# A change to a kernel

A Trainium2 kernel in raw Bass. Each change is traced through the code before it is run; then its result is given, and at the end why.

## The inputs

From the reference program:

~~~python
D_MODEL = 1024
BATCH = 1
SEQ = 256
DEPTH = 2
PLE_DIM = 256
HEAD_DIM = 64
SB_WIDTH = D_MODEL // 4
SB_HEADS = SB_WIDTH // HEAD_DIM
MLA_WIDTH = D_MODEL // 2
MLA_HEADS = MLA_WIDTH // HEAD_DIM
MLA_NOPE_DIM = 64
MLA_ROPE_DIM = 32
MLA_V_DIM = HEAD_DIM
MLA_Q_RANK = 384
MLA_KV_RANK = 256
CONV_WIDTH = D_MODEL // 4
CONV_K = 3
MIX_WIDTH = SB_WIDTH + MLA_WIDTH + CONV_WIDTH
IN_SIZES = (SB_WIDTH, SB_WIDTH, SB_WIDTH,
            MLA_Q_RANK, MLA_KV_RANK, MLA_ROPE_DIM,
            CONV_WIDTH, CONV_WIDTH, CONV_WIDTH)
IN_WIDTH = sum(IN_SIZES)
D_FF = 2816
Q_BLOCK = 128
ROPE_BASE = 10000.0
EPS = 1e-6
NEG_INF = -1e30
GRID_W = 64
CTX_LEN = 256
N_MIXERS = 4
ROPE_THETA = 10000.0
NORM_EPS = 1e-6
NEG_INF_2 = -1e30
DA_HEADS = D_MODEL // (2 * HEAD_DIM)
DA_V_DIM = 2 * HEAD_DIM
SWA_HEADS = D_MODEL // HEAD_DIM
SWA_KV_HEADS = 4
SWA_WINDOW = 128
GA_HEADS = D_MODEL // HEAD_DIM
GA_KV_HEADS = 4
NA_HEADS = D_MODEL // HEAD_DIM
NA_ROWS = 8
NA_COLS = 16
N_GROUPS = 4
def setup_inputs(seed=0):
    out = dict(first_inputs(seed))
    for name, value in second_inputs(seed + 1).items():
        if name != "x":
            out[name + "_2"] = value
    return out
def setup_inputs(seed=0):
    import zlib
    import numpy as np
    out = dict(_drawn_inputs(seed))
    spreads = {}
    factors = {'g_mla_q': 6.288,
     'g_mla_kv': 4.125,
     'g_ffn2_post': 2.867,
     'g_ple_pre': 3.799,
     'mod_b_2': 4.044,
     'norm1_g_2': 8.0,
     'norm2_g_2': 8.0,
     'a_lam_2': 5.555,
     'a_subln_g_2': 8.0,
     'b_sink_2': 8.0,
     'moe_router_g_b_2': 8.0,
     'moe_router_e_b_2': 8.0,
     'final_g_2': 2.887}
    for name, (base, spread) in spreads.items():
        noise = np.random.default_rng([zlib.crc32(name.encode()), seed]).standard_normal(out[name].shape)
        drawn = base * np.exp(spread * noise) if base else spread * noise
        out[name] = jnp.asarray(drawn.astype(out[name].dtype))
    for name, factor in factors.items():
        out[name] = (out[name] * factor).astype(out[name].dtype)
    return out
~~~

## The kernel

This version passes the check below. Parts that the changes do not touch are left out, as marked.

~~~python
from contextlib import ExitStack
import numpy as np
import concourse.bass as bass
from concourse import mybir
F32 = mybir.dt.float32
I32 = mybir.dt.int32
ALU = mybir.AluOpType
ACT = mybir.ActivationFunctionType
AX = mybir.AxisListType.X
ENG = mybir.EngineType
P = 128
D = 1024
KT = D // P
# ... lines 14 to 20 left out
NE = 32
BLOCK = (32, 32)
LAM_INIT = 0.8 - 0.6
MAXROWS = 32 * NE + 2 * 2 * S
ARENA = 53200
BANK = 512
ROPE = slice(64, 96)
class Signal:
    def __init__(self, k, name, count, each=1):
        self.name, self.count, self.sem, self.each = name, count, count[0], each
        self.table, self.known = k.table, k.known
    def up(self, *what):
        self.count[1] += self.each
        self.table[(self.name,) + what] = self.count[1]
        return self.sem, self.each
    def at(self, *what):
        return self.sem, self.known[(self.name,) + what] if self.known else 1
# ... lines 38 to 41 left out
        return self.sem, self.n
SIGNALS = {
# ... lines 44 to 50 stand in the diff
    "act_moe": "moe_weighed", "act_rows": "xr_squared xr_out xr_root", "act_picked": "xs_squared xs_scaled xs_shift xs_out xs_row xs_root", "act_final": "final_squared final_root",
    "dve_setup": "setup_out_dve rope_step cols_out lam_step ready_eps ready_cs0", "dve_norm": "post_paired post_recip post_scaled added norm_recip h_ready",
    "dve_ffn": "raw_gate raw_up ffn_hid mod_out", "dve_mixer": "mx_dve", "dve_ple": "ple_p_out ple_scaled ple_done",
# ... lines 54 to 60 stand in the diff
arrive0 arrive1 arrive2 arrive3 arrive_uq arrive_ukv p_in mod_in0 mod_in1 zeroed
slot0 slot1 slot2 slot3 slot4 slot5 slot6 slot7 slot8 slot9 const3 gain_in sink_in router_in gathered0 gathered1 gathered2 gathered3 stored
""".split()
PICKED_BLOCKS = "picks x_picked x_out x_turned x_ready gated silu hidden h_turned h_ready down y_ready y_out".split()
ROW_BLOCKS = "picks x_picked x_out x_turned x_ready gated silu hidden h_turned h_ready down y_ready puts puts_turned puts_out half_put".split()
def common_constants():
# ... lines 67 to 69 left out
    return {"ident": np.eye(P), "ones": np.ones((P, P)), "sel": sel}
# ... lines 71 to 113 left out
    at, where = 0, {}
# ... lines 115 to 120 left out
class Kernel:
# ... lines 122 to 129 left out
        self.ps = stack.enter_context(nc.psum_tensor("ps", [P, 8, BANK], F32))
# ... lines 131 to 150 left out
    def first_memory(self):
# ... lines 152 to 154 left out
        self.eps, self.zero = self.take(1), self.take(2)
# ... lines 156 to 190 left out
        self.pt = self.arena[:, pt_at:pt_at + 8 * 3 * P].rearrange("p (a b) -> p a b", a=8)
# ... lines 192 to 198 stand in the diff
        self.g1 = [C[:, l * KT:(l + 1) * KT] for l in range(DEPTH)]
# ... lines 200 to 203 left out
        self.rows = [(self.rowst, [a[n].rearrange("l (k p) -> (l k) p", p=P) for n in GAINS]),
# ... lines 205 to 218 left out
        self.Q, self.K, self.V = (self.take(KT, 2 * S) for _ in range(3))
# ... lines 220 to 224 left out
        self.at = self.take(2, 4 * P)
        self.lnA = self.take(2, 2 * KT)
        self.st = self.take(4, 16)
# ... lines 228 to 239 left out
        at = (i * DEPTH + l) * KT
        return self.cols[:, at:at + KT]
    def gain_mla(self, l):
        at = P
        return self.cols[:, at + l * 3:at + l * 3 + 3], self.cols[:, at + 6 + l * 2:at + 6 + l * 2 + 2]
    def conv_w(self, l, i, j):
        at = P + 10 + (l * 3 + i) * 2 + j
        return self.cols[:, at:at + 1]
    def mod_col(self, l, which, k, s):
        at = l * 48 + which * 8 + k
# ... lines 250 to 297 left out
def pe_rows(k, name, src):
# ... lines 299 to 306 left out
    V, s = k.nc.vector, k.s
# ... lines 308 to 320 left out
    V, s = k.nc.vector, k.s
# ... lines 322 to 325 left out
    V, s = k.nc.vector, k.s
    prod = k.cq[:, 1, 0:2 * 64].rearrange("p (a b) -> p a b", a=2)
    lv = k.lt.rearrange("p (a t) b -> p a t b", t=2)
    step = s["lam_step"]
# ... lines 330 to 340 left out
def dve_rope_tables(k):
    V, s, t, R = k.nc.vector, k.s, k.rope_t, ROPE
    step = s["rope_step"]
# ... lines 344 to 370 left out
def pool_setup(k):
# ... lines 372 to 389 left out
        last = pe.matmul(k.ps[:, 0, 0:S], k.c["ones"], k.sq[:, t, :], start=(t == 0), stop=(t == 7))
    last.then_inc(*s["post_summed"].up(l, name))
def dve_post_norm(k, l, name, y, gain):
    V, s, r = k.nc.vector, k.s, k.rscale[:, 0:S]
# ... lines 394 to 428 left out
            pool.tensor_tensor(k.sq[:, t, :], k.X1[:, t, :], k.X1[:, t, :], ALU.mult).then_inc(*s["squares"].up(l, name, t))
        if t >= 2:
            pool.wait_ge(s["squares"].sem, s["squares"].n - (1 if t < KT else 0))
            pool.tensor_tensor(k.sq[:, 0, :], k.sq[:, 0, :], k.sq[:, t - 1, :], ALU.add).then_inc(*s["squares"].up(l, name, "added", t - 1))
# ... lines 433 to 457 left out
    V, s, r = k.nc.vector, k.s, k.rscale[:, S:2 * S]
# ... lines 459 to 583 left out
        last = pe.matmul(k.ps[32 * g:32 * g + 32, bank, :], k.cs[:, t, :], k.mslots[slot][:, t, :], start=(t % 2 == 0), stop=(t % 2 == 1),
                         tile_position=(0, 32 * g), skip_group_check=True)
# ... lines 586 to 590 left out
        last = pe.matmul(k.ps[:, bank, at + 2 * q:at + 2 * q + 2], row[:, q * P:(q + 1) * P], k.c["sel"], start=True, stop=True, skip_group_check=True)
    last.then_inc(*s["mod_turned"].up(l, m))
def dve_modulation_out(k, l, m, bank, at):
    V, s = k.nc.vector, k.s
    V.wait_ge(*s["mod_turned"].at(l, m))
    to = l * 48 + m * 4
# ... lines 597 to 624 left out
    V, s = k.nc.vector, k.s
# ... lines 626 to 655 left out
HALF_OF = {"q": 2, "k": 3, "cq": 0, "ckv": 1, "v": 2, "b": 3, "c": 0, "h": 1}
IN_AT = {"q": (0, S), "k": (S, S), "v": (2 * S, S), "cq": (768, 384), "ckv": (1152, 288), "b": (1440, S), "c": (1696, S), "h": (1952, S)}
def mixer_weight(k, name):
    half, n = HALF_OF[name], IN_AT[name][1]
# ... lines 660 to 672 left out
        at, n = IN_AT[name]
        sp.dma_start(mixer_weight(k, name), win[:, l * KT:(l + 1) * KT, at:at + n]).then_inc(*s[f"arrive{HALF_OF[name]}"].up("in", l, name))
    def load_out(i):
        half = (2, 3, 0, 1)[i]
# ... lines 677 to 698 left out
    rows = k.ybuf.rearrange("(n p) d -> p n d", p=P)
# ... lines 700 to 712 left out
    pe, s, c, ps, h = k.nc.tensor, k.s, k.c, k.ps, k.h
    done, on = s["mx_product"], s["mx_pe"]
# ... lines 715 to 734 left out
        last = product("cq", j, k.banks(4, 2, S)[:, j, :], k.hu)
# ... lines 736 to 742 left out
        last = pe.matmul(ps[ROPE, 7, 0:S], w[:, t, 256:288], h[:, t, :], start=(t == 0), stop=(t == KT - 1), tile_position=(0, 64), skip_group_check=True)
# ... lines 744 to 746 left out
        last = pe.matmul(ps[:, 5, 0:S], c["ones"], k.sq[:, t, :], start=(t == 0), stop=(t == 2), skip_group_check=True)
# ... lines 748 to 753 left out
        last = pe.matmul(ps[:, 2 + hd % 2, (hd // 2) * P:(hd // 2 + 1) * P], k.sbk[r, hd // 2, P:S], k.sbq[r, hd // 2, P:S],
                         start=True, stop=True, skip_group_check=True)
# ... lines 756 to 758 left out
        last = pe.matmul(ps[:, 6, 0:S], c["ones"], k.sq[:, 3 + t, :], start=(t == 0), stop=(t == 1), skip_group_check=True)
# ... lines 760 to 807 left out
    lg = k.sbl
# ... lines 809 to 833 left out
        at = 2 * (hd % 2) + hd // 2
        pe.matmul(ps[o, 3, (hd // 2) * S:(hd // 2 + 1) * S], k.sbv[:, 0, hd * 64:(hd + 1) * 64], az[:, at, 0:S], start=(hd // 2 == 0), stop=False, skip_group_check=True)
        last = pe.matmul(ps[o, 3, (hd // 2) * S + P:(hd // 2 + 1) * S], k.sbv[:, 1, hd * 64:(hd + 1) * 64], az[:, at, S:S + P],
                         start=False, stop=True, skip_group_check=True)
# ... lines 838 to 853 left out
        last = pe.matmul(ps[o, b, col + P:col + S], k.v[:, 1, hd * 64:(hd + 1) * 64], k.pt[:, hd, S:S + P], start=False, stop=True, skip_group_check=True)
# ... lines 855 to 868 left out
    act, s, ps = k.nc.scalar, k.s, k.ps
    up, on = s["mx_act"], s["mx_pe"]
# ... lines 871 to 890 left out
    act.activation(az, az, ACT.Exp, scale=-1.0).then_inc(*up.up())
    act.wait_ge(*up.last())
    act.activation(az, az, ACT.Ln, bias=1.0).then_inc(*up.up(l, "log"))
# ... lines 894 to 926 left out
    V, s, c, ps = k.nc.vector, k.s, k.c, k.ps
    up, on = s["mx_dve"], s["mx_pe"]
# ... lines 929 to 940 left out
    for t, gain, r, root in ((k.cq, gq, k.rscale[:, 0:S], "root_q"), (k.ckv, gkv, k.rscale[:, S:2 * S], "root_kv")):
# ... lines 942 to 946 left out
    z, az, lg = k.sbz, k.sba, k.sbl
# ... lines 948 to 959 left out
    R = ROPE
# ... lines 961 to 982 left out
    scale = float((64 + 32) ** -0.5)
# ... lines 984 to 989 left out
            V.scalar_tensor_tensor(sc, src, scale, mask.unsqueeze(1).broadcast_to([P, n, w]), ALU.mult, ALU.add).then_inc(*up.up(l, "scaled", g))
# ... lines 991 to 1023 left out
    pool.tensor_tensor(k.upad[:, :, 2:S + 2], k.cvc, k.cvh, ALU.mult).then_inc(*s["conv_u"].up(l))
# ... lines 1025 to 1032 left out
    rows = a["p"].rearrange("l a (t q) d -> q (l a t) d", q=P)
# ... lines 1034 to 1050 left out
    pe, s, ps = k.nc.tensor, k.s, k.ps
# ... lines 1052 to 1103 left out
    V, s = k.nc.vector, k.s
# ... lines 1105 to 1128 left out
def columns(w, at, n=512):
# ... lines 1130 to 1143 left out
    for st in streams:
        act.activation(r[:, st * S:(st + 1) * S], k.ps[:, 7, st * S:(st + 1) * S], ACT.Sqrt, scale=1.0 / D, bias=k.eps[:, 0:1]).then_inc(*s["t_root"].up(tag, st))
    for t in range(KT):
        for st in streams:
# ... lines 1148 to 1151 left out
    V, s = k.nc.vector, k.s
    gains = (k.g1 if which == 0 else k.g2)[l]
    r = k.at[:, 0, :]
    for st in streams:
        at = l * 48 + which * 8 + 8
        V.scalar_tensor_tensor(k.lnA[:, st, 0:KT], k.mod[:, at:at + 8, st], 1.0, gains, ALU.add, ALU.mult).then_inc(*s["t_gain"].up())
    V.wait_ge(*s["t_gain"].last())
    for st in streams:
# ... lines 1160 to 1163 left out
        for st in streams:
            c = slice(st * S, (st + 1) * S)
            V.scalar_tensor_tensor(k.h2[:, t, c], k.x[:, t, c], k.lnA[:, st, t:t + 1], r[:, c], ALU.mult, ALU.mult).then_inc(*s["t_normed"].up(tag, t, st))
def pe_project(k, tag, first, slots, ntok, tiles, dup=False, made=None, behind=None):
# ... lines 1168 to 1176 left out
    for j in range(tiles):
# ... lines 1178 to 1186 left out
        for o, m in halves:
            c0 = j * 64 if dup else (j % 4) * P
            for t in range(KT):
                if made is not None and j == 0:
                    pe.wait_ge(*made[t])
                last = pe.matmul(k.ps[o:o + m, j % 4, 0:ntok], w[:, t, c0:c0 + m], k.h2[:, t, 0:ntok], start=(t == 0), stop=(t == KT - 1),
                                 tile_position=(0, o), skip_group_check=True)
# ... lines 1194 to 1209 left out
    V, s = k.nc.vector, k.s
# ... lines 1211 to 1241 left out
    V, s = k.nc.vector, k.s
# ... lines 1243 to 1257 left out
    pe, s, ps = k.nc.tensor, k.s, k.ps
# ... lines 1259 to 1304 left out
    V, s, ps = k.nc.vector, k.s, k.ps
    N = len(items)
    step = s["sc_dve"]
# ... lines 1308 to 1331 left out
    act, s, ps = k.nc.scalar, k.s, k.ps
# ... lines 1333 to 1359 left out
    V, s, ps = k.nc.vector, k.s, k.ps
    N, l = len(items), 1
    step = s["sc_dve"]
# ... lines 1363 to 1389 left out
    act, s, ps = k.nc.scalar, k.s, k.ps
# ... lines 1391 to 1421 left out
    act.activation(k.ss, k.ss, ACT.Sqrt, scale=1.0 / P, bias=k.eps[:, 0:1]).then_inc(*s["o_root"].up())
# ... lines 1423 to 1427 left out
    V, s = k.nc.vector, k.s
# ... lines 1429 to 1446 left out
class Routing:
    def numbers(self, l):
        self.l, self.T = l, (2 * S, S)[l]
        self.nt, self.BL = self.T // P, BLOCK[l]
        self.G = P // self.BL
        self.W, self.F = D // self.G, 512 // self.G
    def choice_tiles(self):
        nt = self.nt
        self.lg = self.small(nt, 36)
# ... lines 1456 to 1458 left out
        self.before = self.small(nt, 32)
        self.nb, self.nbb, self.base, self.ibase = self.small(1), self.small(P), self.small(33), self.small(33).bitcast(I32)
        self.over = self.small(16)
        self.pos, self.dest = self.small(nt, 32), self.small(2, nt)
# ... lines 1463 to 1468 left out
    def small(self, *shape):
        n = int(np.prod(shape))
        v = self.V[:, self.at:self.at + n]
        self.at += n
        assert self.at <= self.end, self.at
        if len(shape) == 2:
            v = v.rearrange("p (a b) -> p a b", a=shape[0])
        if len(shape) == 3:
            v = v.rearrange("p (a b c) -> p a b c", a=shape[0], b=shape[1])
        return v
    def step(self, name, g, i, per):
        return self.n[name].sem, g * per + i + 1
class Picked(Routing):
    def __init__(self, k, l):
        self.numbers(l)
        V, K = k.Vflat, k.Kflat
        self.V, self.at, self.end = V, 0, 4096
        self.wr, self.bias = self.small(KT, 36), self.small(36)
        self.count_banks = (0, 1, 2)
        self.choice_tiles()
        self.idest, self.started = self.small(2, 4).bitcast(I32), self.small(len(PICKED_BLOCKS))
# ... lines 1490 to 1500 stand in the diff
        self.g2 = k.Kflat.rearrange("p (t d) -> p t d", t=4)
        self.n = {n: Signal(k, f"picked_{n}", [k.stack.enter_context(k.nc.semaphore(f"picked_{n}")), 0]) for n in PICKED_BLOCKS}
class Rows(Routing):
    def __init__(self, k, l):
        self.numbers(l)
        V = k.Vflat
        self.V, self.at, self.end = V, 1024, 4096
        self.xe, self.yb = V[:, 0:256], V[:, 512:768]
        self.xeT = V[:, 256:512].rearrange("p (k s) -> p k s", k=KT)
        self.sil, self.hb = V[:, 768:896], V[:, 896:1024]
        self.gates = V[:, 0:1024].rearrange("p (k c) -> p k c", k=KT)
        self.wr, self.bias = self.small(KT, 36), self.small(36)
        self.count_banks = (0, 1, 2)
        self.choice_tiles()
        self.started = self.small(len(ROW_BLOCKS))
        self.hT = self.small(4, 32)
        self.wp, self.wsh, self.wsum, self.bias2, self.zero = self.small(KT, 36), self.small(KT, 36), self.small(36), self.small(36), self.small(72)
        self.stairs, self.gain, self.cols = self.small(2, P), self.small(KT), self.small(2, KT)
        self.gate5 = self.small(256)
        self.ss, self.r = self.small(2, 2), self.small(2)
        self.at_pick, self.at_put = self.small(2, 2), self.small(2, 2)
        self.pick_parts, self.pick = self.small(2, 2, 32), self.small(2, 32)
        self.third(k, 264)
        at = k.at.rearrange("p a b -> p (a b)")
# ... lines 1525 to 1528 left out
def token_rows(k, t, u, n):
    return k.x[:, 4 * t + u:4 * t + u + n, S:2 * S]
def acc_bank(k, t, half):
    return k.ps[:, 4 + 2 * t + half, :].rearrange("p (u c) -> p u c", u=2)
def expert_slots(e):
    return ((2, 3, 4), (5, 0, 1), (6, 7, 9))[e % 3]
ROW_SLOTS = (2, 3, 4, 5, 7, 9, 6, 0, 1, 8)
def row_slots(e):
    return [ROW_SLOTS[(3 * e + i) % 10] for i in range(3)]
def act_router_load(k, m):
# ... lines 1539 to 1541 left out
    act.dma_start(m.bias[:, 0:4], a["moe_router_g_b_2"][l:l + 1, :].broadcast_to([P, 4])).then_inc(*s.up())
    act.dma_start(m.bias[:, 4:36], a["moe_router_e_b_2"][l:l + 1, :].broadcast_to([P, 32])).then_inc(*s.up(l))
def sp_expert_part(k, l, e, i):
# ... lines 1545 to 1548 left out
    if i < 2:
        src = w.rearrange("l e (p k) f -> p (l e) (k f)", p=P)[:, e + l * NE, :]
# ... lines 1551 to 1556 left out
def sp_experts_rows(k, m, first):
    sp, s, l = k.nc.sync, k.s, m.l
    for p in range(3 * NE):
        sp.wait_ge(*(first[ROW_SLOTS[p]] if p < 10 else s["moe_ended"].at(l, "expert", (p - 10) // 3)))
        sp_expert_part(k, l, p // 3, p % 3)
def sp_experts(k, m, first):
    sp, s, l = k.nc.sync, k.s, m.l
    for e in range(NE):
        if e >= 3:
            sp.wait_ge(*s["moe_ended"].at(l, "expert", e - 3))
# ... lines 1567 to 1569 left out
            sp_expert_part(k, l, e, i)
def pe_count(k, m):
# ... lines 1572 to 1577 stand in the diff
    pe.wait_ge(*s["r_dve"].at(l, "blocks"))
    pe.matmul(ps[:, b_base, 0:33], m.nbb[0:32, :], c["tri_e"][0:32, :], start=True, stop=True, skip_group_check=True).then_inc(*s["r_summed"].up(l))
def dve_first_of(k, m, vals, n, mx, eq, oh):
    V, r, nt = k.nc.vector, k.s["r_dve"], m.nt
# ... lines 1582 to 1591 left out
def dve_choice(k, m):
    V, s, ps, c, l, nt, BL = k.nc.vector, k.s, k.ps, k.c, m.l, m.nt, m.BL
    r = s["r_dve"]
    lg, eq, og, o1, o2, leg, O1, O2, A = m.lg, m.eq, m.og, m.o1, m.o2, m.leg, m.O1, m.O2, m.A
# ... lines 1596 to 1598 left out
    V.tensor_tensor(m.ge, lg[:, :, 0:4], m.mg.unsqueeze(2).broadcast_to([P, nt, 4]), ALU.subtract).then_inc(*r.up(l, "group"))
    ogb = og.unsqueeze(3).broadcast_to([P, nt, 4, 8])
    V.tensor_tensor(O1, lg[:, :, 4:36].rearrange("p t (g j) -> p t g j", g=4), ogb, ALU.mult).then_inc(*r.up())
# ... lines 1602 to 1619 left out
    V.wait_ge(*s["r_counted"].at(l))
    V.tensor_scalar(m.over[0:32, 0:15], c["multiples"][0:32, :], float(BL), ps[0:32, b_count, 0:1], ALU.mult, ALU.is_lt).then_inc(*r.up())
# ... lines 1622 to 1630 left out
    for i, chosen in ((0, F1), (1, F2)):
# ... lines 1632 to 1634 left out
        V.tensor_reduce(m.dest[:, i, :], A, AX, ALU.add).then_inc(*r.up())
    V.wait_ge(*r.last())
def dve_weights(k, m):
    V, s, l = k.nc.vector, k.s, m.l
# ... lines 1639 to 1646 left out
    V.reciprocal(m.w[:, 0, :], m.m1).then_inc(*r.up())
# ... lines 1648 to 1650 left out
def first_block(k, m, e, engine):
    nc, last = k.nc, MAXROWS // m.BL
    loaded = nc.values_load(m.ibase[0:1, e:e + 1], engines=(engine,), min_val=0, max_val=last, skip_runtime_bounds_check_because="sums of block counts")
    held = nc.alloc_registers(f"first_block{nc.next_id()}", engines=(engine,))
    nc.regs_alu(held, loaded, 0, op=ALU.max)
    return nc.snap(held, min_val=0, max_val=last)
def pe_project_picked(k, m, first, slots, src):
    pe, s, ps = k.nc.tensor, k.s, k.ps
    for j in range(KT):
# ... lines 1660 to 1667 left out
        last.then_inc(*s["out_tile"].up(0, j))
        if j == 1:
            pe_picked_factors(k, m)
        if j == 2:
# ... lines 1672 to 1683 stand in the diff
    pe.matmul(ps[:, 3, 0:72], k.c["ones"], m.wsum, start=True, stop=True, skip_group_check=True).then_inc(*s["xs_prepared"].up("bias"))
    for st in range(2):
        for half in range(2):
            pe.matmul(ps[:, 4 + 2 * st + half, :], k.c["ones"], m.shifts[:, st, 4 * half:4 * half + 4, :], start=True, stop=True,
                      skip_group_check=True).then_inc(*s["xs_prepared"].up(st, half))
def pe_token_sums(k, m, i):
# ... lines 1690 to 1695 left out
        last = pe.matmul(k.ps[:, 3, 144 + t:145 + t], k.sqb[:, i % 4, t * P:(t + 1) * P], k.c["ones"][:, 0:1], start=False, stop=(i == KT - 1), skip_group_check=True)
    last.then_inc(*s["xs_summed"].up(i))
# ... lines 1698 to 1710 stand in the diff
    act, s, ps = k.nc.scalar, k.s, k.ps
    for i in range(KT):
        act.wait_ge(*s["out_added"].at(0, i))
        if i >= 4:
            act.wait_ge(*s["xs_summed"].at(i - 4))
# ... lines 1716 to 1747 stand in the diff
        V.wait_ge(*s["out_tile"].at(0, j))
        for st in range(2):
# ... lines 1750 to 1754 left out
        if j == 1:
            V.wait_ge(*s["xs_prepared"].at("bias"))
            for st in range(2):
                last = V.tensor_tensor(m.bias2[:, st, :], k.ps[:, 3, 36 * st:36 * st + 36], m.bias, ALU.add)
            last.then_inc(*s["xs_step"].up("bias"))
def dve_picked_factors(k, m):
    V, s = k.nc.vector, k.s
    r = s["xs_step"]
    for st in range(2):
        V.scalar_tensor_tensor(m.gains[:, st, :], k.mod[:, 32:40, st], 1.0, k.g2[0], ALU.add, ALU.mult).then_inc(*r.up("gains"))
    V.wait_ge(*s["router_in"].at(0))
    for st in range(2):
        shift = k.mod[:, 24:32, st]
        V.tensor_tensor(m.wsh[:, st, :, :], m.wr, shift.unsqueeze(2).broadcast_to([P, KT, 36]), ALU.mult)
        V.tensor_tensor(m.shifts[:, st, :, :], k.c["ident"].unsqueeze(1).broadcast_to([P, KT, P]), shift.unsqueeze(2).broadcast_to([P, KT, P]), ALU.mult).then_inc(*r.up())
    V.wait_ge(*r.last())
# ... lines 1771 to 1796 stand in the diff
def dve_router_picked(k, m):
    V, s, ps = k.nc.vector, k.s, k.ps
    r = s["r_dve"]
# ... lines 1800 to 1809 stand in the diff
    V.wait_ge(*m.step("picks", g, 0, 3))
    V.tensor_tensor(m.pick_parts.rearrange("p i t c -> p (i t) c"), m.c["iota"][:, 0:32].unsqueeze(1).broadcast_to([P, 8, 32]),
# ... lines 1812 to 1817 left out
def pe_pick_rows(k, m):
    for t in range(4):
        for q in range(4):
            last = k.nc.tensor.matmul(k.ps[32 * q:32 * q + 32, 1, 0:256], m.pick[:, t, :], m.rows[:, t, 256 * q:256 * q + 256], start=(t == 0), stop=(t == 3),
                                      tile_position=(0, 32 * q), skip_group_check=True)
    last.then_inc(m.n["x_picked"].sem, 1)
def pe_experts_picked(k, m):
# ... lines 1825 to 1831 stand in the diff
    for e in range(NE):
        sl = expert_slots(e)
# ... lines 1834 to 1837 left out
        with pe.Fori(first_block(k, m, e, ENG.PE), first_block(k, m, e + 1, ENG.PE)) as g:
            pe.wait_ge(*m.step("x_ready", g, 1, 1))
            pe.wait_ge(*m.step("hidden", g, 0, 1))
            for wv, a in ((wg, 0), (wu, F)):
                for t in range(KT):
                    for q in range(4):
                        last = pe.matmul(ps[BL * q:BL * q + BL, 0, a:a + F], m.xeT[:, t, :], wv[:, t, F * q:F * q + F], start=(t == 0), stop=(t == KT - 1),
                                         tile_position=(0, BL * q), skip_group_check=True)
# ... lines 1846 to 1856 stand in the diff
            for f in range(4):
                for q in range(4):
                    last = pe.matmul(ps[BL * q:BL * q + BL, 3, 0:W], m.hT[:, f, :], wd[:, f, W * q:W * q + W], start=(f == 0), stop=(f == 3),
                                     tile_position=(0, BL * q), skip_group_check=True)
            last.then_inc(m.n["down"].sem, 1)
        pe.matmul(ps[0:32, 0, 511:512], k.c["ident"][:, 0:32], k.c["ident"][:, 0:1], start=True, stop=True, skip_group_check=True).then_inc(*s["moe_ended"].up(l, "expert", e))
def act_experts_picked(k, m):
    act, s, ps, l, BL, W = k.nc.scalar, k.s, k.ps, m.l, m.BL, m.W
    act.wait_ge(*s["r_dve"].at(l, "based"))
    act.wait_ge(*m.step("x_picked", 0, 1, 1))
    act.activation(m.xe, ps[:, 1, 0:256], ACT.Copy).then_inc(m.n["x_out"].sem, 1)
    for e in range(NE):
        with act.Fori(first_block(k, m, e, ENG.Activation), first_block(k, m, e + 1, ENG.Activation)) as g:
            act.wait_ge(*m.step("gated", g, 1, 1))
            act.wait_ge(*m.step("hidden", g, 0, 1))
# ... lines 1872 to 1883 stand in the diff
    V.tensor_copy(m.xeT.rearrange("p (h j) s -> p j h s", j=2), k.ps[:, 1, 256:512].rearrange("p (j h s) -> p j h s", j=2, h=4)).then_inc(m.n["x_ready"].sem, 1)
def dve_experts_picked(k, m):
    V, s, ps, l, F = k.nc.vector, k.s, k.ps, m.l, m.F
    r = s["r_dve"]
    V.wait_ge(*s["const3"].at(0))
    V.tensor_copy(m.at_pick, m.dest).then_inc(*r.up())
# ... lines 1890 to 1896 stand in the diff
        with V.Fori(first_block(k, m, e, ENG.DVE), first_block(k, m, e + 1, ENG.DVE)) as g:
# ... lines 1898 to 1914 stand in the diff
            pool.indirect_dma_start(home[:, t, :], None, k.ybuf, bass.IndirectOffsetOnAxis(ap=m.idest[:, i, t:t + 1], axis=0)).then_inc(*s[f"gathered{t}"].up(l, i))
def act_combine(k, m):
    act, s, l = k.nc.scalar, k.s, m.l
    act.wait_ge(*s["pool_ended"].at(l))
    for t in range(m.nt):
        act.wait_ge(*s[f"gathered{t}"].at(l, 1))
        act.activation(m.rows[:, t, :], m.rows[:, t, :], ACT.Copy, scale=m.w[:, 0, t:t + 1]).then_inc(*s["moe_weighed"].up(l, t))
def dve_combine(k, m):
    V, s, l, nt = k.nc.vector, k.s, m.l, m.nt
    V.wait_ge(*s["pool_ended"].at(l))
    for t in range(-1, nt):
        if t + 1 < nt:
            V.wait_ge(*s["moe_weighed"].at(l, t + 1))
            V.scalar_tensor_tensor(m.rows[:, t + 1, :], m.g2[:, t + 1, :], m.w[:, 1, t + 1:t + 2], m.rows[:, t + 1, :], ALU.mult, ALU.add).then_inc(*s["moe_combined"].up(l, t + 1))
        for n in (2 * t, 2 * t + 1) if t >= 0 else ():
            V.wait_ge(*s["moe_turned"].at(l, n))
# ... lines 1931 to 1935 left out
def pe_combine(k, m):
    pe, s, l = k.nc.tensor, k.s, m.l
    for n in range(2 * m.nt):
# ... lines 1939 to 1944 left out
        last.then_inc(*s["moe_turned"].up(l, n))
def pe_project_rows(k, m, first, slots, src):
    pe, s, ps = k.nc.tensor, k.s, k.ps
    for j in range(KT):
# ... lines 1949 to 1956 left out
        last.then_inc(*s["out_tile"].up(1, j))
# ... lines 1958 to 1973 left out
        last = pe.transpose(k.ps[:, 4 + 2 * t + i // 4, (i % 4) * P:(i % 4 + 1) * P], k.x[:, i, t * P:(t + 1) * P], k.c["ident"])
    last.then_inc(*s["xr_turned"].up(i))
def pe_row_factors(k, m):
# ... lines 1977 to 1981 left out
    for q in range(4):
        last = pe.matmul(ps[32 * q:32 * q + 32, 3, 128:384], k.c["ones"][:, 0:32], m.gates[:, 2 * q:2 * q + 2, :], start=True, stop=True,
                         tile_position=(0, 32 * q), skip_group_check=True)
# ... lines 1985 to 2025 left out
def dve_row_factors(k, m):
    V, s, c = k.nc.vector, k.s, m.c
    r = s["xr_step"]
    shift, scale, gate = (k.mod[:, 48 + 8 * i:56 + 8 * i, 0] for i in (3, 4, 5))
# ... lines 2030 to 2076 left out
def pe_pick(k, m, bank=1):
    for t in range(2):
        for q in range(4):
            rows = token_rows(k, t, 0, 4).rearrange("p u (r v c) -> p v c u r", v=4, c=2)[:, q, :, :, :]
            last = k.nc.tensor.matmul(k.ps[32 * q:32 * q + 32, bank, 0:256], m.pick[:, t, :], rows, start=(t == 0), stop=(t == 1),
                                      tile_position=(0, 32 * q), skip_group_check=True)
    last.then_inc(m.n["x_picked"].sem, 1)
def pe_turn_picked(k, m):
    for c in range(2):
        last = k.nc.tensor.transpose(k.ps[:, 1, 256 + c * P:256 + (c + 1) * P], m.xe[:, c * P:(c + 1) * P], k.c["ident"])
    last.then_inc(m.n["x_turned"].sem, 1)
def pe_put(k, m, second, stop=False):
    for q in range(4):
        R, t = slice(32 * q, 32 * q + 32), (q + second) % 2
        last = k.nc.tensor.matmul(acc_bank(k, t, q // 2)[:, q % 2, :], m.putT[R, t, :], m.yb[R, :], start=False, stop=stop,
                                  tile_position=(32 * q, 0), skip_group_check=True)
    return last
def pe_experts_rows(k, m):
    pe, s, ps, l, BL, W, F = k.nc.tensor, k.s, k.ps, m.l, m.BL, m.W, m.F
# ... lines 2096 to 2100 left out
    for e in range(NE):
# ... lines 2102 to 2106 left out
        with pe.Fori(first_block(k, m, e, ENG.PE), first_block(k, m, e + 1, ENG.PE)) as g:
            pe.wait_ge(*m.step("x_ready", g, 2, 2))
            pe.wait_ge(*m.step("hidden", g, 0, 1))
            for wv, a in ((wg, 0), (wu, F)):
                for t in range(KT):
                    for q in range(4):
                        last = pe.matmul(ps[BL * q:BL * q + BL, 0, a:a + F], m.xeT[:, t, :], wv[:, t, F * q:F * q + F], start=(t == 0), stop=(t == KT - 1),
                                         tile_position=(0, BL * q), skip_group_check=True)
# ... lines 2115 to 2134 left out
            for f in range(4):
                for q in range(4):
                    last = pe.matmul(ps[BL * q:BL * q + BL, 3, 0:W], m.hT[:, f, :], wd[:, f, W * q:W * q + W], start=(f == 0), stop=(f == 3),
                                     tile_position=(0, BL * q), skip_group_check=True)
            last.then_inc(m.n["down"].sem, 1)
        pe.matmul(ps[0:32, 0, 511:512], k.c["ident"][:, 0:32], k.c["ident"][:, 0:1], start=True, stop=True, skip_group_check=True).then_inc(*s["moe_ended"].up(l, "expert", e))
    total = first_block(k, m, NE, ENG.PE)
# ... lines 2142 to 2220 left out
def act_final(k):
    act, s = k.nc.scalar, k.s
    act.activation(k.lnA[:, 1, KT + 1:KT + 2], k.eps, ACT.Sqrt)
    act.wait_ge(*s["acc_done"].at())
    for t in range(2):
        act.activation(token_rows(k, t, 0, 4), acc_rows(k, t), ACT.Square, accum_out=k.ss[:, t:t + 1]).then_inc(*s["final_squared"].up(t))
        act.wait_ge(*s["final_squared"].last())
        act.activation(k.ss[:, t:t + 1], k.ss[:, t:t + 1], ACT.Sqrt, scale=1.0 / D, bias=k.eps[:, 0:1]).then_inc(*s["final_root"].up(t))
def dve_final(k, m):
# ... lines 2230 to 2232 left out
    for t in range(2):
        V.wait_ge(*s["final_root"].at(t))
        V.reciprocal(k.ss[:, t:t + 1], k.ss[:, t:t + 1]).then_inc(*step.up())
# ... lines 2236 to 2247 left out
def sp_program(k, ms, out):
# ... lines 2249 to 2257 left out
    sp.wait_ge(*s["zeroed"].at(1, D // 2))
# ... lines 2259 to 2262 left out
        sp_chunk(k, n, n, columns(w, 512 * n))
    w = a["a_w_o_2"][0]
# ... lines 2265 to 2271 stand in the diff
    sp_chunk(k, 10, 4, columns(w, D, S))
    sp_chunk(k, 11, 5, columns(w, D + S, S), s["moe_ended"].at(0, "expert", 31))
# ... lines 2274 to 2277 left out
    sp_experts_rows(k, ms[1], {2: s["pr_tile"].at("q1", 3), 3: s["pr_tile"].at("q1", 7), 4: s["pr_tile"].at("k1", 3), 5: s["v_tile"].at("v1", 3),
                               7: done, 9: done, 6: probs_read, 0: s["out_tile"].at(1, 3), 1: s["out_tile"].at(1, 7), 8: s["out_tile"].at(1, 7)})
# ... lines 2280 to 2365 left out
def dve_program(k, ms):
# ... lines 2367 to 2374 left out
    V.wait_ge(*s["zeroed"].at(1, D // 2))
# ... lines 2376 to 2397 left out
def pool_program(k, ms):
    pool, s = k.nc.gpsimd, k.s
    pool_setup(k)
    ready = first_x(k)
    for l in range(DEPTH):
        pool_prepare(k, l, "ffn0", ready)
        pool_prepare(k, l, "mix", added_before(k, l, "ffn0"))
        pool_mixer(k, l)
# ... lines 2406 to 2412 stand in the diff
        k = Kernel(nc, stack, totals, aps)
# ... lines 2414 to 2437 left out
~~~

## The check

Each version is built for the chip and then run in the instruction-level simulator with its race detector on. The run must end, and the outputs must be finite and agree with the reference within bounds. A version can fail by a data race, a semaphore race, a deadlock, NaN or inf, wrong values, a read of memory that it has not written, or a refusal by the build. The simulator fills memory that was never written with NaN and refuses most reads of bytes that still belong to an earlier tile.

## Change 1, to the kernel above

~~~diff
--- before.py
+++ after.py
@@ -44,7 +44,7 @@
     "pe_setup": "setup_turned cols_turned", "pe_norm": "post_summed norm_summed", "pe_gate_up": "ffn_gu", "pe_down": "ffn_down",
     "pe_mod": "mod_product mod_turned", "pe_mixer": "mx_product mx_pe", "pe_ple": "ple_product ple_p_turned", "pe_tokens": "t_summed",
     "pe_project": "pr_tile pr_rot", "pe_values": "v_tile", "pe_attend": "sc_done tw_turned av_done", "pe_out": "o_turned out_tile",
-    "pe_router": "r_logits r_turned r_rows_turned r_counted r_summed", "pe_moe": "moe_ended moe_turned", "pe_rows": "xr_turned xr_prepared acc_done", "pe_picked": "xs_prepared xs_summed xs_turned",
+    "pe_router": "r_logits r_turned r_rows_turned r_counted r_summed", "pe_moe": "moe_ended moe_turned", "pe_rows": "xr_turned xr_prepared acc_done", "pe_picked": "xs_prepared xs_summed xs_turned xs_shifted",
     "act_setup": "setup_out_act rope_sin cs_ready lam_exp", "act_norm": "post_squared post_root made norm_root", "act_ffn": "ffn_silu mod_row",
     "act_mixer": "mx_act", "act_ple": "ple_gated", "act_tokens": "t_squared t_root t_made", "act_project": "pr_copied", "act_values": "v_out_act",
     "act_attend": "sc_exp wt_act tw_act av_squared av_out_act", "act_out": "o_root o_out", "act_router": "r_act r_rows_out",
@@ -54,7 +54,7 @@
     "dve_tokens": "t_gain t_recip t_normed", "dve_project": "pr_cos pr_sin pr_out", "dve_values": "v_out_dve",
     "dve_attend": "sc_dve wt_dve tw_dve av_out_dve", "dve_out": "o_recip o_scaled out_added", "dve_router": "r_logits_out r_dve",
     "dve_moe": "moe_combined moe_added", "dve_rows": "xr_step", "dve_picked": "xs_step", "dve_final": "final_step",
-    "pool_setup": "zeros_set upad_zero", "pool_squares": "squares conv_u", "pool_moe": "rows_made pool_ended",
+    "pool_setup": "zeros_set upad_zero", "pool_squares": "squares conv_u", "pool_moe": "pool_ended",
 }
 LOADS = """
 const0 const1 const2 pos_in x_in ctx_in rows0 rows1 rows2 rows3 lam_in
@@ -192,7 +192,7 @@
         self.stat = self.take(4, 8)
         self.mslots = [self.arena[:, at:at + 8 * 512].rearrange("p (k f) -> p k f", k=KT) for at in (pt_at, v_at)]
         self.mrow = self.sq[:, 0:2, :].rearrange("p a b -> p (a b)")
-        self.ybuf = self.nc.dram_tensor("expert_out", [MAXROWS, D], F32).ap()
+        self.ybuf = self.nc.dram_tensor("expert_out", [MAXROWS + 2 * P, D], F32).ap()
         self.zeros = self.take(D // 2)
         self.y = self.hu
         C = self.cols2[:, 0, :]
@@ -1490,11 +1490,13 @@
         self.wp, self.wsum, self.bias2, self.zero = self.small(2, KT * 36).rearrange("p s (k e) -> p s k e", k=KT), self.small(72), self.small(2, 36), self.small(148)
         self.gains, self.r = self.small(2, KT), self.small(4)
         self.at_pick, self.pick_parts, self.pick = self.small(2, 4), self.small(2, 4, 32), self.small(4, 32)
-        self.xe, self.xeT, self.yb = self.small(256), self.small(KT, 32), self.small(256)
+        self.xe, self.xeT = self.small(256), self.small(KT, 32)
         self.sil, self.hb, self.hT = self.small(P), self.small(P), self.small(4, 32)
         self.third(k, 32)
         self.shifts = K[:, 0:2048].rearrange("p (s k c) -> p s k c", s=2, k=KT)
-        self.scaled = K[:, 2048:3072].rearrange("p (i c) -> p i c", i=2)
+        self.scaled = [K[:, at:at + 512] for at in (2048, 2560, 0, 512, 1024, 1536, 1024, 1536)]
+        self.root, self.rootT = K[:, 3648:3776], K[:, 3776:3904]
+        self.yring = k.at.rearrange("p a b -> p (a b)")
         self.wsh = K[:, 3072:3648].rearrange("p (s k e) -> p s k e", s=2, k=KT)
         self.shift_rows = k.pad[:, 2048:4096].rearrange("p (s d) -> p s d", s=2)
         self.rows = k.hflat.rearrange("p (t d) -> p t d", t=4)
@@ -1572,6 +1574,8 @@
     pe, s, ps, c, l, nt = k.nc.tensor, k.s, k.ps, k.c, m.l, m.nt
     b_ranks, b_count, b_base = m.count_banks
     pe.wait_ge(*s["r_dve"].at(l, "chosen"))
+    if l == 0:
+        pe.wait_ge(*s["xs_out"].at(2, 0))
     pe.matmul(ps[0:32, b_count, 0:1], m.before[:, nt - 1, :], c["ones"][:, 0:1], start=True, stop=True, skip_group_check=True)
     pe.matmul(ps[:, b_ranks, 0:nt * 32], c["tri_lt"], m.A, start=True, stop=False, skip_group_check=True)
     pe.matmul(ps[:, b_ranks, 32:nt * 32], c["ones"], m.before[:, 0:nt - 1, :], start=False, stop=True, skip_group_check=True).then_inc(*s["r_counted"].up(l))
@@ -1672,12 +1676,13 @@
             pe.wait_ge(*s["xs_step"].at("bias"))
             pe.matmul(ps[:, 3, 0:148], k.c["ones"], m.zero, start=True, stop=False, skip_group_check=True)
             pe_token_sums(k, m, 0)
-            pe_turn_scaled(k, m, 0)
         if j >= 2:
             pe_token_sums(k, m, j - 1)
+        if j >= 5:
             pe_turn_scaled(k, m, j - 1)
     pe_token_sums(k, m, KT - 1)
     pe_turn_scaled(k, m, KT - 1)
+    pe_finish_rows(k, m)
 def pe_picked_factors(k, m):
     pe, s, ps = k.nc.tensor, k.s, k.ps
     pe.wait_ge(*s["xs_step"].at("factors"))
@@ -1698,13 +1703,37 @@
 def pe_turn_scaled(k, m, i):
     pe, s = k.nc.tensor, k.s
     pe.wait_ge(*s["xs_scaled"].at(i))
-    if i == 0:
+    if i == 4:
         pe.wait_ge(*s["xs_shift"].at(1, 1))
-    if i == 4:
-        pe.wait_ge(*s["xs_out"].at(3, 0))
     for t in range(4):
-        last = pe.transpose(k.ps[:, 4 + t, (i % 4) * P:(i % 4 + 1) * P], m.scaled[:, i % 2, t * P:(t + 1) * P], k.c["ident"])
+        last = pe_turn_piece(k, m, t, i)
     last.then_inc(*s["xs_turned"].up(i))
+HALF_BANKS = {(0, 0): 2, (1, 0): 0, (2, 0): 1, (3, 0): 3, (0, 1): 4, (1, 1): 5, (2, 1): 6, (3, 1): 7}
+HALVES = ((0, 0), (1, 0), (2, 0), (3, 1), (0, 1), (1, 1), (2, 1), (3, 0))
+def pe_turn_piece(k, m, t, i):
+    return k.nc.tensor.matmul(k.ps[:, HALF_BANKS[t, i // 4], (i % 4) * P:(i % 4 + 1) * P], m.scaled[i][:, t * P:(t + 1) * P], k.c["ident"], start=(i % 4 == 0), stop=False,
+                              is_transpose=True, skip_group_check=True)
+def pe_turn_half(k, m, t):
+    for i in range(4):
+        pe_turn_piece(k, m, t, i)
+def pe_shift_half(k, m, t, half):
+    R = slice(32 * t, 32 * t + 32)
+    k.nc.tensor.matmul(k.ps[:, HALF_BANKS[t, half], :], m.rootT[R, :], m.shift_rows[R, t // 2, 512 * half:512 * half + 512], start=False, stop=True,
+                       tile_position=(32 * t, 0), skip_group_check=True).then_inc(*k.s["xs_shifted"].up(t, half))
+def pe_finish_rows(k, m):
+    pe, s = k.nc.tensor, k.s
+    pe.wait_ge(*s["xs_root"].at())
+    pe.transpose(k.ps[:, 1, 0:P], m.root, k.c["ident"]).then_inc(*s["xs_turned"].up("root"))
+    pe_turn_half(k, m, 0)
+    pe_turn_half(k, m, 1)
+    pe.wait_ge(*s["xs_row"].at())
+    pe_turn_half(k, m, 2)
+    for t, half in HALVES[:4]:
+        pe_shift_half(k, m, t, half)
+    pe.wait_ge(*s["r_dve"].at(0, "logits"))
+    pe_turn_half(k, m, 3)
+    for t, half in HALVES[4:]:
+        pe_shift_half(k, m, t, half)
 def permuted(row, half):
     return row.rearrange("p (b j a) -> p b j a", b=KT, j=KT)[:, :, 4 * half:4 * half + 4, :]
 def act_project_picked(k, m):
@@ -1716,32 +1745,24 @@
         act.activation(k.sqb[:, i % 4, :], k.x[:, i, :], ACT.Square).then_inc(*s["xs_squared"].up(i))
         if i == 0:
             act.wait_ge(*s["xs_step"].at("gains"))
-        if i >= 2:
+        if i >= 6:
             act.wait_ge(*s["xs_turned"].at(i - 2))
         for st in range(2):
             c = slice(st * S, (st + 1) * S)
-            last = act.activation(m.scaled[:, i % 2, c], k.x[:, i, c], ACT.Copy, scale=m.gains[:, st, i:i + 1])
+            last = act.activation(m.scaled[i][:, c], k.x[:, i, c], ACT.Copy, scale=m.gains[:, st, i:i + 1])
         last.then_inc(*s["xs_scaled"].up(i))
         if i == 1:
             for st in range(2):
                 for half in range(2):
                     act.wait_ge(*s["xs_prepared"].at(st, half))
-                    act.activation(permuted(m.shift_rows[:, st, :], half), ps[:, 4 + 2 * st + half, :].rearrange("p (j a b) -> p b j a", j=4, b=KT),
-                                   ACT.Copy).then_inc(*s["xs_shift"].up(st, half))
-        if i == KT - 1:
-            act.wait_ge(*s["xs_summed"].at(i))
-            act.activation(m.r, ps[:, 3, 144:148], ACT.Sqrt, scale=1.0 / D, bias=k.eps[:, 0:1]).then_inc(*s["xs_root"].up())
-        if i == 3:
-            act.wait_ge(*s["xs_turned"].at(3))
-            for t in range(4):
-                act.activation(permuted(m.rows[:, t, :], 0), ps[:, 4 + t, :].rearrange("p (j a b) -> p b j a", j=4, b=KT), ACT.Copy).then_inc(*s["xs_out"].up(t, 0))
+                    act.activation(m.shift_rows[:, st, 512 * half:512 * half + 512], ps[:, 4 + 2 * st + half, :], ACT.Copy).then_inc(*s["xs_shift"].up(st, half))
         if i == 5:
             act.activation(k.lnA[:, 0, KT:KT + 1], k.eps, ACT.Sqrt)
+    act.wait_ge(*s["xs_summed"].at(KT - 1))
+    act.activation(m.root.rearrange("p (t c) -> p t c", t=4)[:, :, 0], ps[:, 3, 144:148], ACT.Sqrt, scale=1.0 / D, bias=k.eps[:, 0:1]).then_inc(*s["xs_root"].up())
     act.activation(k.lnA[:, 0, KT:KT + 1], k.eps, ACT.Exp)
-    act.wait_ge(*s["xs_turned"].at(KT - 1))
-    act.wait_ge(*s["xs_step"].at("factor"))
-    for t in range(4):
-        act.activation(permuted(m.rows[:, t, :], 1), ps[:, 4 + t, :].rearrange("p (j a b) -> p b j a", j=4, b=KT), ACT.Copy, scale=m.r[:, t:t + 1]).then_inc(*s["xs_out"].up(t, 1))
+    act.wait_ge(*s["xs_turned"].at("root"))
+    act.activation(m.rootT, ps[:, 1, 0:P], ACT.Copy).then_inc(*s["xs_row"].up())
 def dve_project_picked(k, m):
     V, s = k.nc.vector, k.s
     for j in range(KT):
@@ -1771,26 +1792,16 @@
     for st in range(2):
         V.tensor_reduce(m.wsum[:, 36 * st:36 * st + 36], m.wsh[:, st, :, :].rearrange("p k e -> p e k"), AX, ALU.add)
         V.tensor_tensor(m.wp[:, st, :, :], m.wr, m.gains[:, st, :].unsqueeze(2).broadcast_to([P, KT, 36]), ALU.mult)
+    V.memset(m.root, 0.0)
     V.memset(m.zero, 0.0).then_inc(*r.up("factors"))
-def pool_rows(k, m):
-    pool, s = k.nc.gpsimd, k.s
-    pool.wait_ge(*s["xs_shift"].at(1, 1))
-    for t in range(4):
-        pool.wait_ge(*s["xs_out"].at(t, 1))
-        row = permuted(m.rows[:, t, :], 1)
-        pool.tensor_tensor(row, row, permuted(m.shift_rows[:, t // 2, :], 1), ALU.add).then_inc(*s["rows_made"].up(t, 1))
-    for t in range(4):
-        pool.wait_ge(*s["xs_row"].at(t))
-        row = permuted(m.rows[:, t, :], 0)
-        pool.tensor_tensor(row, row, permuted(m.shift_rows[:, t // 2, :], 0), ALU.add).then_inc(*s["rows_made"].up(t, 0))
 def act_router_picked(k, m):
     act, s, l = k.nc.scalar, k.s, m.l
     act.wait_ge(*s["r_dve"].at(l, "group"))
     act.activation(m.ge, m.ge, ACT.Exp).then_inc(*s["r_act"].up(l, "group"))
-    act.wait_ge(*s["xs_out"].at(3, 0))
-    for t in range(4):
-        row = permuted(m.rows[:, t, :], 0)
-        act.activation(row, row, ACT.Copy, scale=m.r[:, t:t + 1]).then_inc(*s["xs_row"].up(t))
+    for t, half in HALVES:
+        act.wait_ge(*s["xs_shifted"].at(t, half))
+        act.activation(permuted(m.rows[:, t, :], half), k.ps[:, HALF_BANKS[t, half], :].rearrange("p (j a b) -> p b j a", j=4, b=KT), ACT.Copy,
+                       scale=m.r[:, t:t + 1]).then_inc(*s["xs_out"].up(t, half))
     act.wait_ge(*s["r_dve"].at(l, "second"))
     act.activation(m.m2, m.m2, ACT.Exp).then_inc(*s["r_act"].up(l, "second"))
     act.activation(k.lnA[:, 1, KT:KT + 1], k.eps, ACT.Silu)
@@ -1800,10 +1811,10 @@
     for i, name in enumerate(PICKED_BLOCKS):
         V.memset(m.started[:, i:i + 1], 0.0).then_inc(*m.n[name].up())
     V.wait_ge(*s["xs_root"].at())
-    V.reciprocal(m.r, m.r).then_inc(*s["xs_step"].up("factor"))
+    V.reciprocal(m.r, m.root.rearrange("p (t c) -> p t c", t=4)[:, :, 0]).then_inc(*s["xs_step"].up("factor"))
     V.wait_ge(*s["xs_step"].last())
     for t in range(4):
-        V.scalar_tensor_tensor(m.lg[:, t, :], ps[:, 3, 36 * t:36 * t + 36], m.r[:, t:t + 1], m.bias2[:, t // 2, :], ALU.mult, ALU.add).then_inc(*r.up())
+        V.scalar_tensor_tensor(m.lg[:, t, :], ps[:, 3, 36 * t:36 * t + 36], m.r[:, t:t + 1], m.bias2[:, t // 2, :], ALU.mult, ALU.add).then_inc(*r.up(m.l, "logits"))
     dve_choice(k, m)
 def dve_places(k, m, g, wait=True):
     V = k.nc.vector
@@ -1825,7 +1836,7 @@
     pe, s, ps, l, BL, W, F = k.nc.tensor, k.s, k.ps, m.l, m.BL, m.W, m.F
     pe.wait_ge(*s["r_dve"].at(l, "based"))
     pe.wait_ge(*m.step("picks", 0, 2, 3))
-    pe.wait_ge(*s["rows_made"].at(3, 0))
+    pe.wait_ge(*s["xs_out"].at(*HALVES[-1]))
     pe_pick_rows(k, m)
     pe.wait_ge(*m.step("x_out", 0, 1, 1))
     pe_turn_picked(k, m)
@@ -1846,11 +1857,11 @@
             last.then_inc(m.n["gated"].sem, 1)
             pe.wait_ge(*m.step("picks", g, 5, 3))
             pe_pick_rows(k, m)
-            pe.wait_ge(*m.step("x_out", g, 2, 1))
-            pe_turn_picked(k, m)
             pe.wait_ge(*m.step("hidden", g, 1, 1))
             pe.wait_ge(*m.step("h_ready", g, 0, 1))
             pe.transpose(ps[:, 2, 0:P], m.hb, k.c["ident"]).then_inc(m.n["h_turned"].sem, 1)
+            pe.wait_ge(*m.step("x_out", g, 2, 1))
+            pe_turn_picked(k, m)
             pe.wait_ge(*s[f"slot{sl[2]}"].at("expert", l, e))
             pe.wait_ge(*m.step("h_ready", g, 1, 1))
             pe.wait_ge(*m.step("y_ready", g, 0, 1))
@@ -1872,12 +1883,16 @@
             act.activation(m.sil, ps[:, 0, 0:m.F], ACT.Silu).then_inc(m.n["silu"].sem, 1)
             act.wait_ge(*m.step("x_picked", g, 2, 1))
             act.activation(m.xe, ps[:, 1, 0:256], ACT.Copy).then_inc(m.n["x_out"].sem, 1)
+            act_store_rows(k, m, g)
             act.wait_ge(*m.step("down", g, 1, 1))
-            act.wait_ge(*m.step("y_out", g, 0, 64))
-            act.activation(m.yb, ps[:, 3, 0:W], ACT.Copy).then_inc(m.n["y_ready"].sem, 1)
-            act.wait_ge(*m.step("y_ready", g, 1, 1))
-            for q in range(4):
-                act.dma_start(k.ybuf[bass.ds(g * BL, BL), W * q:W * q + W], m.yb[BL * q:BL * q + BL, :]).then_inc(m.n["y_out"].sem, 16)
+            act.activation(m.yring[:, bass.ds((g & 1) * W, W)], ps[:, 3, 0:W], ACT.Copy).then_inc(m.n["y_ready"].sem, 1)
+    act_store_rows(k, m, first_block(k, m, NE, ENG.Activation))
+def act_store_rows(k, m, g):
+    act, BL, W = k.nc.scalar, m.BL, m.W
+    act.wait_ge(*m.step("y_ready", g, 0, 1))
+    act.wait_ge(*m.step("y_out", g, 0, 64))
+    for q in range(4):
+        act.dma_start(k.ybuf[bass.ds(g * BL, BL), W * q:W * q + W], m.yring[BL * q:BL * q + BL, bass.ds(((g + 1) & 1) * W, W)]).then_inc(m.n["y_out"].sem, 16)
 def dve_picked_turned(k, m, g):
     V = k.nc.vector
     V.wait_ge(*m.step("x_turned", g, 1, 1))
@@ -1890,7 +1905,7 @@
     V.wait_ge(*r.last())
     dve_places(k, m, 0, wait=False)
     dve_weights(k, m)
-    V.tensor_copy(m.idest, m.dest).then_inc(*r.up(l, "routed"))
+    V.tensor_scalar(m.idest, m.dest, 32.0, None, ALU.add).then_inc(*r.up(l, "routed"))
     dve_picked_turned(k, m, 0)
     dve_places(k, m, 1)
     for e in range(NE):
@@ -1898,17 +1913,17 @@
             V.wait_ge(*m.step("silu", g, 1, 1))
             V.wait_ge(*m.step("h_turned", g, 0, 1))
             V.tensor_tensor(m.hb, m.sil, ps[:, 0, F:2 * F], ALU.mult).then_inc(m.n["hidden"].sem, 1)
-            dve_picked_turned(k, m, g + 1)
             V.wait_ge(*m.step("h_turned", g, 1, 1))
             V.wait_ge(*m.step("down", g, 0, 1))
             V.tensor_copy(m.hT, ps[:, 2, 0:P].rearrange("p (h s) -> p h s", h=4)).then_inc(m.n["h_ready"].sem, 1)
+            dve_picked_turned(k, m, g + 1)
             dve_places(k, m, g + 2)
 def pool_experts(k, m):
     pool, s, l = k.nc.gpsimd, k.s, m.l
     pool.wait_ge(*s["r_dve"].at(l, "based"))
     total = first_block(k, m, NE, ENG.Pool)
     pool.wait_ge(*s["moe_ended"].at(l, "expert", NE - 1))
-    pool.wait_ge(*m.step("y_out", total, 0, 64))
+    pool.wait_ge(*m.step("y_out", total + 1, 0, 64))
     pool.tensor_tensor(m.nb, m.nb, m.nb, ALU.add).then_inc(*s["pool_ended"].up(l))
     for t in range(m.nt):
         for i, home in enumerate((m.rows, m.g2)):
@@ -2265,7 +2280,7 @@
     sp_chunk(k, 6, 0, columns(w, 0), s["pr_tile"].at("q0", 3))
     sp_chunk(k, 7, 1, columns(w, 512), s["pr_tile"].at("q0", 7))
     sp_experts(k, ms[0], {2: s["pr_tile"].at("k0", 3), 3: s["pr_tile"].at("k0", 7), 4: s["v_tile"].at("v0", 3), 5: s["v_tile"].at("v0", 7),
-                          0: s["out_tile"].at(0, 3), 1: s["out_tile"].at(0, 7), 6: s["rows_made"].at(3, 0), 7: s["xs_turned"].at(7), 9: s["out_tile"].at(0, 7)})
+                          0: s["out_tile"].at(0, 3), 1: s["out_tile"].at(0, 7), 6: s["xs_shifted"].at(*HALVES[-1]), 7: s["xs_shifted"].at(*HALVES[-1]), 9: s["out_tile"].at(0, 7)})
     w = a["b_w_qkv_2"][0]
     sp_chunk(k, 8, 2, columns(w, 0), s["moe_ended"].at(0, "expert", 30))
     sp_chunk(k, 9, 3, columns(w, 512))
@@ -2406,7 +2421,6 @@
         pool_prepare(k, l, "ffn1", added_before(k, l, "mix"))
         pool_prepare(k, l, "ple", added_before(k, l, "ffn1"))
         ready = added_before(k, l, "ple")
-    pool_rows(k, ms[0])
     pool_experts(k, ms[0])
 def program(nc, totals, aps, out):
     with ExitStack() as stack:
~~~

### Trace

1. The hunks, in order.
 - Signals: `xs_shifted` added, `rows_made` dropped.
 - `ybuf` grows by 2P = 256 rows.
 - `Picked`: `yb` goes; `scaled` becomes eight 512-column views of K; `root`/`rootT` take K 3648:3904; `yring` is a view of `k.at`.
 - `pe_count` (layer 0) waits `xs_out(2,0)`.
 - `pe_project_picked`: only tiles 4..7 turn inside the loop; `pe_finish_rows` follows.
 - New PE helpers turn into `HALF_BANKS` and add the shift by a 32-row matmul.
 - `act_project_picked`: scaling waits only from i = 6; shift rows stay unpermuted; root and its transpose are made at the end.
 - DVE factors zero `root`; `pool_rows` goes; ACT evacuates eight halves in `act_router_picked`.
 - The reciprocal reads `root`; logits get a key.
 - Expert loop: PE turn and DVE copy move later; ACT stores one block late from a two-slot ring; `idest` gains 32; pool waits `total + 1`.
 - SP slots 6 and 7 wait `xs_shifted`; the `pool_rows` call goes.

2. Lifetimes of `scaled`. The offsets are 2048, 2560, 0, 512, 1024, 1536, 1024, 1536. Entries 2..5 overlay `shifts` (K 0:2048), which PE reads in the four `xs_prepared(st, half)` matmuls. Does ACT overwrite `shifts` early? At i = 1 ACT waits all four `xs_prepared`, and entry 2 is written at i = 2. Entry 6 reuses entry 4 and waits `xs_turned(4)`; entry 7 reuses entry 5 and waits `xs_turned(5)`. Entries 0..3 are never reused, so `pe_turn_half` finds them intact after `xs_scaled(7)`.
 Progress: PE turns 4 at j = 5 and 5 at j = 6, while ACT's i = 6 and i = 7 also need tiles 6 and 7. No circular wait arises.

3. `root` in K. 4096 columns exist and 3904 are used; `wsh` ends at 3648. `V.memset(m.root, 0.0)` precedes the memset that signals "factors"; PE waits that, and ACT reaches its write through `xs_summed(7)`. ACT fills columns 0, 32, 64, 96. PE waits `xs_root`, so the whole transpose input is written. The reciprocal has the same signal. This closes.

4. Banks at the finish. Tile banks for the projection are in omitted lines. `xs_root` follows `xs_summed(7)`, hence `xs_squared(7)`, hence `out_added(0,7)`: all projection tiles have been read by then.
 The root transpose goes to bank 1 and halves 0, 1 to banks 2, 0. Half 2 goes to bank 1, after `xs_row`, which ACT raises when its bank 1 read completes. Half 3 goes to bank 3, where DVE reads the logits; `pe.wait_ge(*s["r_dve"].at(0, "logits"))` precedes it. Four increments share that key, and `table` keeps the last, so all four reads are covered.
 Banks 4..7 held the shift products. `xs_shift(1,1)` at i = 4 covers ACT's reads.

5. Written-bits. For each half, piece i%4 = 0 has `start=True` and clears the bank over all four quadrants. Pieces 1..3 have `start=False` on columns whose bits are clear, so they overwrite. The Trainium skill states that an fp32 transpose does set its bits (the exception is bf16/fp8 output). The shift matmul, `start=False` over 512 columns, therefore adds. No other start in that bank comes between: the bank 1 root transpose precedes half 2's start.
 Are two row tiles writing one bank? The shift for (t, half) writes its own bank: 2, 0, 1, 7, 4, 5, 6, 3. All eight differ, so row tiles do not share a bank.

6. Arithmetic. `rootT[32t, p]` is the root of token p in tile t; the other 31 rows of the quadrant are zero because of the memset. The product is root × shift, and ACT multiplies by `m.r` = 1/root, giving normalised x plus shift. Shift columns (j, c) of a half match the transposed columns (i%4, c); both are permuted once on exit. Stream t // 2 is right for four 128-token tiles. Both operands start at partition 32t, matching `tile_position=(32 * t, 0)`. This is correct.

7. Waits around routing. ACT: "group", then eight `xs_shifted`, then "second". PE's half 3 needs only logits, which precede "group". DVE then blocks on PE's `r_counted` and waits for ACT's exp results only later, while PE finishes the halves without DVE. `pe_count` waits `xs_out(2,0)`, third in `HALVES`, so banks 2, 0, 1 have been read before counts overwrite them. Bank 3's last read is `xs_out(3,0)`, waited before experts run. There is no cycle.
 `m.r` is read by ACT after "group", which follows "factor" on DVE.

8. Expert loop, with baseline 1 on each signal. PE at g: `x_ready` ≥ g+2, `hidden` ≥ g+1, gate, pick, `hidden` ≥ g+2, h transpose, `x_out` ≥ g+3, turn, `h_ready` ≥ g+2, down.
 DVE at g: `hidden`, `h_turned` ≥ g+2, `h_ready`, then `x_turned` ≥ g+3. ACT at g: silu, `x_picked` ≥ g+3, `x_out`, store, `down` ≥ g+2.
 For g = 0: pick makes `x_picked` 3; ACT makes `x_out` 3; DVE makes `hidden` 2; PE transposes, then turns; DVE makes `h_ready` 2 and `x_ready` 3; down follows. g = 1 needs `x_ready` 3. Each wait is met by an earlier action.
 Bank 1: PE turns after ACT's read, and picks again only after `x_ready` shows DVE's read is complete. `xeT` is overwritten only after silu, hence after gate matmuls completed.

9. The ring. W = 256. Block g is copied to columns (g&1)·256; `act_store_rows(g)` reads ((g+1)&1)·256, which is block g−1, and writes rows 32g. At g = 0 it stores columns 256:512 that no block wrote. Are they NaN? `k.at[:, 0, :]` is `r` in the token norm, filled over both 256-column streams in layer 0, so bytes exist; rows 0:32 are never gathered because `idest` is offset by 32.
 Overwrite: at g the copy goes over block g−2, stored by call g−1. Call g waits `y_out` ≥ 64g+1, the full count of calls 0..g−1, all four DMAs each. `y_ready` ≥ g+1 covers the copy of g−1. Before the last call, `total` blocks exist; it stores block total−1 at rows 32·total. Calls 0..total make 64(total+1)+1, exactly the pool wait.

10. Bounds and neighbours. MAXROWS = 1024 + 1024 = 2048, so total ≤ 64 and the last row is 2079 < 2304. The zeroing loop is partly omitted; 2304/128 = 18 stays even.
 Ring offsets need `&` and a dynamic SBUF slice on a loop value; offsets 0 and 256 stay within 1024. Builder support for `&` with a known range is not in the printed lines. Other users of `k.at` during layer 0's experts, if any, are omitted too; no printed line shows one.

11. SP: slots 6 and 7 wait for the last shift matmul, the last read of `shift_rows`. The signal is raised by PE before experts, so no circular wait arises. No printed use of `rows_made` remains.

12. Weighing. The riskiest new access is the late ring store, closed by `act.wait_ge(*m.step("y_out", g, 0, 64))`; the bank 3 reuse is closed by the "logits" wait. What remains is the builder's handling of `g & 1` and unseen users of `k.at`. The forecast is a pass.

Verdict before the run: it passes the check (chance of passing: 77 in 100).

### Result

The version passed the check.

## Why change 1 passed

A near version failed with a semaphore race:

~~~text
SemaphoreRace: Activation (I-17448) waits for semaphore $201 picked_y_out >= 257, which can be met by Activation (I-17285) (incremented it to 209), Activation (I-17296) (incremented it to 225), Activation (I-17307) (incremented it to 241), Activation (I-17318) (incremented it to 257) and also by Activation (I-17465) (incremented it to 401), Activation (I-17476) (incremented it to 417), Activation (I-17487) (incremented it to 433), Activation (I-17498) (incremented it to 449): on hardware the wait may pass after either.
~~~

From that version to this one (the hunks that bear on the fault; 4 others are left out):

~~~diff
--- before.py
+++ after.py
@@ -1533,5 +1533,4 @@
 def acc_bank(k, t, half):
     return k.ps[:, 4 + 2 * t + half, :].rearrange("p (u c) -> p u c", u=2)
-RING_AHEAD = 3 * 64 + 1
 def expert_slots(e):
     return ((2, 3, 4), (5, 0, 1), (6, 7, 9))[e % 3]
@@ -1808,8 +1810,5 @@
     r = s["r_dve"]
     for i, name in enumerate(PICKED_BLOCKS):
-        if name == "y_out":
-            V.memset(m.started[:, i:i + 1], 0.0).then_inc(m.n[name].sem, RING_AHEAD)
-        else:
-            V.memset(m.started[:, i:i + 1], 0.0).then_inc(*m.n[name].up())
+        V.memset(m.started[:, i:i + 1], 0.0).then_inc(*m.n[name].up())
     V.wait_ge(*s["xs_root"].at())
     V.reciprocal(m.r, m.root.rearrange("p (t c) -> p t c", t=4)[:, :, 0]).then_inc(*s["xs_step"].up("factor"))
@@ -1885,10 +1884,14 @@
             act.wait_ge(*m.step("x_picked", g, 2, 1))
             act.activation(m.xe, ps[:, 1, 0:256], ACT.Copy).then_inc(m.n["x_out"].sem, 1)
+            act_store_rows(k, m, g)
             act.wait_ge(*m.step("down", g, 1, 1))
-            act.wait_ge(m.n["y_out"].sem, g * 64 + 1)
-            act.activation(m.yring[:, bass.ds((g & 3) * W, W)], ps[:, 3, 0:W], ACT.Copy).then_inc(m.n["y_ready"].sem, 1)
-            act.wait_ge(*m.step("y_ready", g, 1, 1))
-            for q in range(4):
-                act.dma_start(k.ybuf[bass.ds(g * BL, BL), W * q:W * q + W], m.yring[BL * q:BL * q + BL, bass.ds((g & 3) * W, W)]).then_inc(m.n["y_out"].sem, 16)
+            act.activation(m.yring[:, bass.ds((g & 1) * W, W)], ps[:, 3, 0:W], ACT.Copy).then_inc(m.n["y_ready"].sem, 1)
+    act_store_rows(k, m, first_block(k, m, NE, ENG.Activation))
+def act_store_rows(k, m, g):
+    act, BL, W = k.nc.scalar, m.BL, m.W
+    act.wait_ge(*m.step("y_ready", g, 0, 1))
+    act.wait_ge(*m.step("y_out", g, 0, 64))
+    for q in range(4):
+        act.dma_start(k.ybuf[bass.ds(g * BL, BL), W * q:W * q + W], m.yring[BL * q:BL * q + BL, bass.ds(((g + 1) & 1) * W, W)]).then_inc(m.n["y_out"].sem, 16)
 def dve_picked_turned(k, m, g):
     V = k.nc.vector
~~~

The place most easily broken is the store's completion count. `act_store_rows` waits `m.step("y_out", g, 0, 64)`, which is 64g + 1, before it issues its four DMAs. At that wait calls 0..g−1 have added at most 64g to the baseline 1, so the threshold equals everything issued, and only the full landing of every earlier store meets it. The copy into `yring` after call g therefore reuses a slot whose store is complete.

The near version seeded `y_out` with `RING_AHEAD` = 193 and waited `g * 64 + 1` with more stores outstanding. At g = 4 that is 257. Block 0 raises the count 193→257, the message's 209, 225, 241, 257. Block 3 ends at 193 + 256 = 449, the message's 401 to 449. With blocks 0..3 issued, block 3's increments can stand in for block 0's, and slot 0 may be overwritten while still being read.

The deciding rule comes from the message and agrees with the Trainium skill's DMA page: with two DMAs in flight on one semaphore, a wait may pass on the later one's increments.

The trace in hindsight. The forecast was right. Step 9 decided it: "the full count of calls 0..g−1" is exactly what the near version lacked; recounted, 1 + 64g at call g and 64(total + 1) + 1 for the pool wait.

A false step. Step 1: "only tiles 4..7 turn inside the loop". Inside, `if j >= 5` turns j − 1, so 4, 5 and 6; tile 7 turns after the loop. Step 2 depends on nothing from it.

Steps 4, 9 and 10 leaned on left-out lines: projection banks, the fill of `k.at`, its other users, and builder support for `g & 1`. The pass settles that the last builds, and that the checker saw no conflict on `k.at`. The chip is not run.

To carry over. When stores from a ring count completions on one semaphore, check that each wait's threshold equals everything issued so far, or that every increment issued beyond it is ordered after the ones it counts; a lower threshold with later DMAs in flight that are not so ordered can be met by the wrong ones.
